# A change to a kernel

A Trainium2 kernel in raw Bass. Each change is traced through the code before it is run; then its result is given, and at the end why.

## The inputs

From the reference program:

~~~python
D_MODEL = 1024
BATCH = 1
SEQ = 256
DEPTH = 2
CTX_LEN = 256
GRID_W = 64
RET_HEADS = 4
RET_DK = 128
RET_DV = 128
RET_W = RET_HEADS * RET_DV
RET_CHUNK = 128
NA_HEADS = 8
NA_DH = 64
NA_W = NA_HEADS * NA_DH
NA_WIN_ROWS = 8
NA_WIN_COLS = 16
NA_ROW_BLOCK = 8
GQA_HEADS = 8
GQA_KV_HEADS = 2
GQA_DH = 64
GQA_W = GQA_HEADS * GQA_DH
GQA_KV_W = GQA_KV_HEADS * GQA_DH
Q_BLOCK = 128
ROPE_THETA = 10000.0
EPS = 1e-6
N_BRANCH = 3
IN_SPLITS = (RET_W, RET_W, RET_W, RET_W, NA_W, NA_W, NA_W, NA_W, GQA_W, GQA_KV_W, GQA_KV_W, GQA_W, N_BRANCH * D_MODEL)
IN_COLS = 4 * RET_W + 4 * NA_W + 2 * GQA_W + 2 * GQA_KV_W + N_BRANCH * D_MODEL
N_MIXERS = 2
N_A = (DEPTH + 1) // 2
N_B = DEPTH // 2
D_FF = 2816
LRU_WIDTH = D_MODEL
LRU_HEADS = 16
LRU_HEAD_DIM = LRU_WIDTH // LRU_HEADS
LRU_C = 8.0
CONV_WIDTH = 4
SG_WIDTH = D_MODEL
SG_HEADS = 8
SG_HEAD_DIM = SG_WIDTH // SG_HEADS
CHUNK = 128
NORM_EPS = 1e-6
_drawn_inputs = setup_inputs
def setup_inputs(seed=0):
    out = dict(first_inputs(seed))
    for name, value in second_inputs(seed + 1).items():
        if name != "x":
            out[name + "_2"] = value
    return out
def setup_inputs(seed=0):
    import zlib
    import numpy as np
    out = dict(_drawn_inputs(seed))
    spreads = {}
    factors = {'norm_w': 2.894,
     'ret_gn_w': 5.487,
     'na_rpb': 8.0,
     'q_norm_w': 8.0,
     'k_norm_w': 8.0,
     'rec_gate_a_b_2': 60.81,
     'rec_gate_x_b_2': 32.919,
     'sg_v_norm_2': 3.601}
    for name, (base, spread) in spreads.items():
        noise = np.random.default_rng([zlib.crc32(name.encode()), seed]).standard_normal(out[name].shape)
        drawn = base * np.exp(spread * noise) if base else spread * noise
        out[name] = jnp.asarray(drawn.astype(out[name].dtype))
    for name, factor in factors.items():
        out[name] = (out[name] * factor).astype(out[name].dtype)
    return out
~~~

## The kernel

This version passes the check below. Parts that the changes do not touch are left out, as marked.

~~~python
from contextlib import ExitStack
import numpy as np
import concourse.bass as bass
from concourse import mybir
F32 = mybir.dt.float32
F32R = mybir.dt.float32r
ALU = mybir.AluOpType
ACT = mybir.ActivationFunctionType
AX_X = mybir.AxisListType.X
P = 128
D = 1024
KC = D // P
SEQ = 256
BOTH = 2 * SEQ
# ... lines 15 to 25 left out
RAW = 6
SPLIT = 3
# ... lines 28 to 36 left out
def tile_order():
    out = [("ada", layer, section, k) for layer, section in ADA_FIRST for k in range(KC)]
    for layer in range(DEPTH):
        ada = [("ada", *section, k) for section in ADA_BESIDE for k in range(KC)] if layer == 0 else []
        slots = list(ADA_SLOTS) if layer == 0 else [0] * len(ADA_SLOTS)
        def beside(tile):
            count = slots.pop(0)
# ... lines 44 to 63 left out
    for layer in range(DEPTH):
# ... lines 65 to 87 left out
        cols = slice(P * n, P * n + P)
        if kind == "ada":
            out[t] = a["ada_w"][layer][P * which[1]:P * which[1] + P, D * n:D * n + D]
        elif kind in ("gq", "gg"):
            out[t] = column_tile(a["w_in"][layer], IN_AT[kind] + GQA_COLS[n])
        elif kind in IN_AT:
# ... lines 94 to 96 left out
        elif kind in ("w_na_o", "w_ret_o"):
# ... lines 98 to 100 left out
        elif kind in ("ffn_g", "ffn_u"):
# ... lines 102 to 172 left out
class Step:
    def __init__(self, kind, n, rows=None, m_spread=None, spread=None, chunks=None, first=None, last=None, units=None, how=None, up_n=None, add_n=None, at=None, b=None, base=None, before=None, bias=None, blocks=None,
                 bn_at=None, br=None, branch=None, c=None, cols=None, dc=None, evac=None, f=None,
                 first_half=None, g=None, gate=None, h=None, half_n=None, hp=None, j=None, job=None, k=None,
                 key_at=None, keys=None, layer=None, live=None, m=None, m_n=None, mixer=None, norm=None,
                 o_use=None, outs=None, part=None, s_use=None, slot=None, sq=None, src=None, t=None,
                 t_use=None, t_uses=None, tile=None, turn=None, u=None, up=None, what=None):
        self.kind, self.n = kind, n
        self.rows, self.m_spread, self.spread = rows, m_spread, spread
        self.chunks, self.first, self.last, self.units, self.how, self.up_n = chunks, first, last, units, how, up_n
        self.add_n, self.at, self.b, self.base = add_n, at, b, base
        self.before, self.bias, self.blocks, self.bn_at = before, bias, blocks, bn_at
        self.br, self.branch, self.c, self.cols = br, branch, c, cols
        self.dc, self.evac, self.f, self.first_half = dc, evac, f, first_half
        self.g, self.gate, self.h, self.half_n = g, gate, h, half_n
        self.hp, self.j, self.job, self.k = hp, j, job, k
        self.key_at, self.keys, self.layer, self.live = key_at, keys, layer, live
        self.m, self.m_n, self.mixer, self.norm = m, m_n, mixer, norm
        self.o_use, self.outs, self.part, self.s_use = o_use, outs, part, s_use
        self.slot, self.sq, self.src, self.t = slot, sq, src, t
        self.t_use, self.t_uses, self.tile, self.turn = t_use, t_uses, tile, turn
        self.u, self.up, self.what = u, up, what
class Schedule:
    def __init__(self):
        self.steps = []
        self.counts = {}
        self.uses = {}
        self.tile = 0
# ... lines 201 to 206 stand in the diff
        n = self.counts.get(kind, 0)
        self.counts[kind] = n + 1
        return n
    def use(self, bank):
        n = self.uses.get(bank, 0)
        self.uses[bank] = n + 1
        return n
    def add(self, kind, **fields):
# ... lines 215 to 220 stand in the diff
    def fill(self, slots=1):
        for _ in range(slots):
# ... lines 223 to 228 stand in the diff
        self.due.append([parts, add_step])
    def turn_due(self):
# ... lines 231 to 237 left out
    def product(self, what, src, n, blocks=KC, parts=(3, 3, 2), **fields):
        kind = TILES[self.tile][0]
        assert kind == what, (kind, what, self.tile)
        first_half = blocks < KC and self.half == 0
        job = Step(kind="job", n=self.use("G"), tile=self.tile, src=src, cols=n, blocks=blocks, what=what,
                   first_half=first_half, half_n=self.count("half") if first_half else None, **fields)
# ... lines 244 to 249 stand in the diff
            at += part
            self.part_done()
            self.fill()
        if blocks == KC:
# ... lines 254 to 257 left out
def schedule_layer(s, layer, h_norm):
    live = BOTH if layer == 0 else SEQ
    blocks = live // P
    groups = []
    first = {"h": h_norm}
    def src():
        return dict(src="h", norm=first.pop("h", None))
    def proj(what, n):
        return s.product(what, n=n, **src())
    def key(name, g):
# ... lines 268 to 289 stand in the diff
            for b in range(blocks):
                x = b < 2
                units.append(Step(kind="unit", n=s.count("unit"), g=g, hp=hp, b=b, keys=BOTH if x else SEQ,
                                  key_at=0 if x else SEQ, bias=x and g.branch == "na"))
        for u in units:
            u.bias_n = s.count("biased") if u.bias else None
            u.last = u is units[-1]
        g.units = units
        g.last_unit = units[-1]
        def slot(i):
            def run():
                if i < len(units):
                    u = units[i]
                    u.s_use = s.use("S")
                    s.add("scores", u=u)
                if 0 <= i - 1 < len(units):
                    u = units[i - 1]
                    u.t_use = s.use("T")
                    s.add("turn_probs", u=u)
                if 0 <= i - 2 < len(units):
                    u = units[i - 2]
                    u.o_use = s.use("O")
                    s.add("values", u=u)
            return run
        slots = [slot(i) for i in range(len(units) + 2)]
# ... lines 315 to 322 stand in the diff
        def decay():
            g.decay = s.add("decay", g=g)
        def slot(j):
            def run():
                cols = live if j >= 2 else SEQ
                st = s.add("ret_scores", g=g, j=j, cols=cols, s_use=s.use("S"))
                g.last_scores = st
            return run
# ... lines 331 to 337 stand in the diff
        key("nk", g)
        value("nv", g)
        query("nq", g)
        gate("ng", g)
        s.drain()
        s.background = softmax_units(g)
    ada = [(section, k) for section in ADA_BESIDE for k in range(KC)] if layer == 0 else []
    slots = list(ADA_SLOTS) if ada else [0] * len(ADA_SLOTS)
    def ada_tiles():
        count = slots.pop(0)
# ... lines 348 to 350 left out
    for h in range(4):
# ... lines 352 to 361 left out
        s.background = retention_units(g)
    merged = {"mg": [None, None]}
    def merge(branch, q, last_out):
        br = ("na", "ret", "gqa").index(branch)
# ... lines 366 to 372 stand in the diff
            s.drain()
        for i, dc in enumerate((2 * q, 2 * q + 1)):
            job = s.product(f"w_{branch}_o", n=live, src=f"o_{branch}", blocks=4, norm=None, parts=None,
                            outs=last_out)
            st = s.add("merge", job=job, dc=dc, br=br, gate=mg[i], cols=live,
                       add_n=s.count("add") if br else None, m_n=s.count("m") if br == 2 else None)
# ... lines 379 to 381 left out
    for q in range(4):
        merge("na", q, na[-1])
    s.drain()
# ... lines 385 to 395 stand in the diff
        def rotate(st):
            rot = s.add("rotate", norm=st, g=g, what=what, m=s.use("M"))
            if what == "key":
# ... lines 399 to 405 stand in the diff
    ada_tiles()
    for c in range(4):
        g = new_group("gqa", c)
        g.kv = kv
        norm_job("gq", g, "query", live)
        gate("gg", g)
# ... lines 412 to 418 stand in the diff
    for q in range(4):
        merge("gqa", q, gqa[-1])
    s.drain()
    norm = new_norm(s, live if layer == 0 else SEQ)
# ... lines 423 to 429 stand in the diff
def ada_tile(s, section, k):
    if k == 0:
        s.section = Step("section", s.count("section"), layer=section[0], c=section[1],
                         t_uses=[s.use("T"), s.use("T")])
# ... lines 434 to 436 left out
    if k == KC - 1:
# ... lines 438 to 440 left out
        def turn():
            done.m = s.use("M")
            s.add("ada_turn", u=done)
        s.later(2, turn)
# ... lines 445 to 462 stand in the diff
               h=s.count("h") if split else None, t_use=s.use("T") if norm.how == "out" else None)
    norm.chunks.append(st)
    return st
def build_schedule():
# ... lines 467 to 471 left out
    ups = [s.add("turn_in", k=k, t_use=s.use("T")) for k in range(KC)]
    s.turn_due()
    norm = new_norm(s, BOTH)
# ... lines 475 to 479 left out
    for layer in range(DEPTH):
        if layer:
            rms(s, norm)
        norm.how, norm.layer = "ada", layer
# ... lines 484 to 486 left out
        norm = schedule_layer(s, layer, norm)
    norm.how, norm.layer = "residual", ("final_norm_w", 0)
    rms(s, norm)
    before, norm = norm, new_norm(s, SEQ, "h", ("ffn1_norm", 0))
    for q in range(KC // 2):
        ups = [normed(s, before, k) for k in (2 * q, 2 * q + 1)]
        follow(s, norm, q, [None] * (2 * q) + ups)
    for layer in range(DEPTH):
        norm = schedule_ffn(s, norm, "h", ("mix_norm", layer))
        mixer = schedule_recurrent if layer == 0 else schedule_spatial
        norm = mixer(s, norm, ("ffn2_norm", layer))
        norm = schedule_ffn(s, norm, *((("h", ("ffn1_norm", 1))) if layer == 0 else ("out", ("final_norm", 0))))
# ... lines 499 to 504 left out
def schedule_ffn(s, norm, how, weight):
    norm.m, norm.rows = s.use("M"), s.count("rows")
    norm.m_spread = s.use("M")
    ffn = s.add("ffn", t=s.tile, norm=norm, job=s.uses["G"], s_use=s.uses["S"])
    s.tile += 3 * FC
    after = new_norm(s, SEQ, how, weight)
    ups = []
    for q in range(KC // 2 + 1):
        if q < KC // 2:
            ups += [s.add("ffn_residual", u=ffn, k=q)] * 2
        if q:
# ... lines 516 to 544 stand in the diff
def schedule_spatial(s, norm, weight):
    turns = []
    def turn(c):
        turns.append(s.add("sg_turn", c=c, t_use=s.use("T")))
    def mix(c):
        s.add("sg_mix", c=c, turn=turns[c], s_use=s.use("S"))
    vnorm = new_norm(s, SEQ, "v", ("sg_v_norm", 0))
    for n in range(KC):
# ... lines 553 to 559 stand in the diff
        job = s.product("sg_u", n=SEQ, src="h", norm=None)
# ... lines 561 to 571 stand in the diff
    return mixer_out(s, "sg_o", 1, weight)
def mixer_out(s, what, mixer, weight):
    norm = new_norm(s, SEQ, "h", weight)
    ups = []
    for n in range(KC):
# ... lines 577 to 583 stand in the diff
        return 3 * i + 4 if i < FC - 1 else 3 * FC - 1
    return (0 if i == 0 else 3 * i - 1) + (which == "u")
def block_kernel(nc, weights, params, consts, tokens, rpb, gate_a, gate_x, spatial, spatial_b, out):
    schedule = build_schedule()
    steps = schedule.steps
    ctx = ExitStack()
    with ctx:
# ... lines 591 to 613 left out
        square = sb("square", [P, 2, BOTH])
# ... lines 615 to 619 left out
        def C_(name):
            at = CONST_AT[name]
            return con[:, at:at + dict(CONSTS)[name]]
# ... lines 623 to 655 left out
        abs_dif = hb("abs_dif", [P, 3 * P])
# ... lines 657 to 662 left out
        sum_sq = scaled[:, 0, :]
# ... lines 664 to 681 left out
        sg_v = sb("sg_v", [P, KC, SEQ], stack=mixer)
        sg_u = sb("sg_u", [P, KC, SEQ], stack=mixer)
        sg_vt = sb("sg_vt", [P, 2, SEQ], stack=mixer)
        ws = sb("ws", [P, KC, P], stack=mixer)
# ... lines 686 to 688 left out
        bank = [ctx.enter_context(nc.psum_tensor(f"bank{i}", [P, 512], F32)) for i in range(8)]
        G, S, T, O, M = bank[0:2], bank[2:4], bank[4:6], bank[6], bank[7]
# ... lines 691 to 700 left out
        par_landed, con_landed, tok_landed = sem("par_landed"), sem("con_landed"), sem("tok_landed")
        set_up_dve, set_up_act, set_up_pool = sem("set_up_dve"), sem("set_up_act"), sem("set_up_pool")
        squared, sq_added = sem("squared"), sem("sq_added")
# ... lines 704 to 724 left out
        mix_zero, mix_landed = sem("mix_zero"), sem("mix_landed")
# ... lines 726 to 729 left out
        v_ready, v_normed, ws_cut = sem("v_ready"), sem("v_normed"), sem("ws_cut")
        mix_step = sem("mix_step")
        rows_stored = sem("rows_stored")
        def evacuated(job):
            return g_free[job.n % 2], job.n // 2 + 1
# ... lines 735 to 740 left out
        def residual_ready(up, k):
            if up.kind == "turn_in":
                return t_out(up.t_use)
            if up.kind in ("gated_residual", "plain_residual"):
# ... lines 745 to 756 stand in the diff
            if which == "q":
                return q_s[:, g.slot, :]
# ... lines 759 to 769 left out
        Q_SCALE = {"na": DH ** -0.5, "ret": 1.0}
        K_SCALE = {"na": 1.0, "ret": float(np.float32(P) ** np.float32(-0.5))}
# ... lines 772 to 778 stand in the diff
            for t in range(RAW):
                sp.dma_start(raw[:, t, :], weights[t, :, :]).then_inc(raw_landed[t], 16)
# ... lines 781 to 794 left out
        def _(pool):
            pool.memset(eps[:, :], EPS).then_inc(set_up_pool, 1)
            pool.memset(neg_half[:, :], -0.5).then_inc(set_up_pool, 1)
            reader = [None, None]
            def bias_step(st):
                g = st.g
                slot = g.c % 2
                if reader[slot] is not None:
                    pool.wait_ge(biased, reader[slot] + 1)
                pool.dma_start(bias[:, slot, :, :], rpb[g.layer, g.c]).then_inc(bias_landed[slot], 16)
                pool.wait_ge(con_landed, 16)
                pool.wait_ge(bias_landed[slot], 16 * (st.n // 2 + 1))
# ... lines 807 to 809 left out
            def decay_step(st):
# ... lines 811 to 813 left out
                pool.affine_select(out=fwd, in_=fwd, compare_op=ALU.is_ge, fill=0.0, base=-P,
                                   pattern=[[1, DECAY]], channel_multiplier=-1).then_inc(decay_cut, 1)
                pool.affine_select(out=bwd, in_=bwd, compare_op=ALU.is_ge, fill=0.0, base=P,
                                   pattern=[[-1, DECAY]], channel_multiplier=1).then_inc(decay_cut, 1)
# ... lines 818 to 825 left out
            def rotate_step(st):
                pool.wait_ge(m_free, st.norm.spread.m + 1)
                dst = g_buf(st.g, "k" if st.what == "key" else "q")
                pool.tensor_tensor(head_rows[:, st.n % 2, 0:SEQ], dst[:, 0:SEQ], C_("cos"), ALU.mult).then_inc(cos_ready, 1)
            def merge_step(st):
                if st.br == 0:
                    return
# ... lines 833 to 842 stand in the diff
                    .then_inc(rstd_rows, 1)
            def rms_step(st):
                row_rstd_of(st.norm.m, st.norm.cols // P)
# ... lines 846 to 852 stand in the diff
                if st.add_n:
                    pool.wait_ge(sq_added, st.add_n)
                pool.tensor_tensor(sum_sq[:, 0:n], sum_sq[:, 0:n], square_of(st), ALU.add).then_inc(sq_added, 1)
            def ffn_step(st):
# ... lines 857 to 865 left out
                scale_silu(0)
                scale_silu(1)
# ... lines 868 to 873 stand in the diff
                pool.wait_ge(h_lo_ready, st.norm.chunks[KC - 1].h + 1)
                if st.n == 0:
                    pool.memset(gate_w[:, :, :, :], 0.0).then_inc(mix_zero, 1)
                    pool.wait_ge(mix_zero, 1)
                    for i, w in enumerate((gate_a, gate_x)):
                        halves = w.rearrange("(n two) i j -> two i n j", two=2)
                        for j in range(2):
                            at = slice(DH * j, DH * j + DH)
                            pool.dma_start(gate_w[at, i, :, at], halves[j]).then_inc(mix_landed, 16)
                else:
                    pool.dma_start(ws[:, :, :], spatial.rearrange("h p q -> p h q")).then_inc(mix_landed, 16)
                    rows = spatial_b.rearrange("h p -> (h p)").partition_broadcast(P)
                    pool.dma_start(ws_b[:, :, :].rearrange("p h q -> p (h q)"), rows).then_inc(mix_landed, 16)
            def rec_gates_step(st):
                pool.wait_ge(*s_out(st.s_use))
                v = g_x[:, st.c, :]
                pool.tensor_tensor(v, v, r_conv[:, st.c, :], ALU.mult).then_inc(gated_ready, 1)
            def rec_root_step(st):
                pool.wait_ge(root_out, st.n + 1)
                pool.wait_ge(gated_ready, st.n + 1)
# ... lines 894 to 900 stand in the diff
                    reader[st.u.g.c % 2] = st.u.bias_n
                if st.kind in run:
                    run[st.kind](st)
        @block.scalar
        def _(act):
            act.dma_start(par[:, :], params).then_inc(par_landed, 16)
            act.dma_start(con[:, :], consts).then_inc(con_landed, 16)
# ... lines 908 to 911 left out
            nc.scalar.activation(c_silu[:, :, 0], P_("c"), ACT.Silu).then_inc(set_up_act, 1)
            nc.scalar.activation(c_silu[:, :, 1], P_("c_ctx"), ACT.Silu).then_inc(set_up_act, 1)
            act.wait_ge(set_up_act, 2)
            nc.scalar.activation(c_split[:, :, 0:2], c_silu[:, :, :], ACT.Copy).then_inc(set_up_act, 1)
            nc.scalar.activation(log_g[:, 0, :], P_("decay"), ACT.Exp).then_inc(set_up_act, 1)
            nc.scalar.activation(lam[:, 0, :], P_("rec_lambda"), ACT.Abs).then_inc(set_up_act, 1)
            act.wait_ge(set_up_act, 5)
            nc.scalar.activation(lam[:, 1, :], lam[:, 0, :], ACT.Exp, scale=-1.0).then_inc(set_up_act, 1)
# ... lines 920 to 928 stand in the diff
            def ada_rows_step(st):
                u = st.u
                if u.n:
                    act.wait_ge(m_full, last["section"].m + 1)
                last["section"] = u
                for j, use in enumerate(u.t_uses):
                    if j == 0:
                        act.wait_ge(t_full, use + 1)
                    else:
                        act.wait_ge(tile_used, u.tile + 1)
                    nc.scalar.activation(ada_rows[u.n >= len(ADA_FIRST)][:, 512 * j:512 * j + 512], T[use % 2][0:4, :], ACT.Copy)\
                        .then_inc(t_free[use % 2], 1)
            def split(t, r, t_static=None):
                base = 0 if r is None else r * RAW
                act.wait_ge(raw_landed[t % RAW], 16 * (t // RAW + 1) if r is None else r * 16 + 16 * (t // RAW + 1))
                if t >= SPLIT:
                    act.wait_ge(tile_used, base + (t - SPLIT + 1))
                nc.scalar.activation(w_hi[:, t % SPLIT, :], raw[:, t % RAW, :], ACT.Copy).then_inc(hi_ready, 1)
            def turn_in_step(st):
                if st.k % 2:
                    return
                act.wait_ge(t_full, st.t_use + 1)
# ... lines 951 to 958 stand in the diff
                    .then_inc(squared, 1)
            def split_x_step(st):
                act.wait_ge(*residual_ready(st.up, st.k))
# ... lines 962 to 989 left out
            def gate_step(st):
                act.wait_ge(*complete(st.job))
                if last["gate"] is not None:
                    act.wait_ge(*evacuated(last["gate"].job))
# ... lines 994 to 996 left out
            def merge_gate_step(st):
                act.wait_ge(*complete(st.job))
                if st.before is not None:
                    act.wait_ge(*evacuated(st.before.job))
                nc.scalar.activation(merge_tanh[:, st.slot, 0:st.cols], G[st.job.n % 2][:, 0:st.cols], ACT.Tanh,
                                     scale=0.5).then_inc(g_free[st.job.n % 2], 1)
            def merge_step(st):
                if st.br < 2:
                    return
                act.wait_ge(added, st.add_n + 1)
                nc.scalar.activation(m_hi[:, st.dc, 0:st.cols], m[:, st.dc, 0:st.cols], ACT.Copy, scale=0.5)\
                    .then_inc(m_hi_ready, 1)
            def scores_step(st):
                u = st.u
                act.wait_ge(max_ready, u.n + 1)
                nc.scalar.activation(probs[:, u.n % 2, 0:u.keys], S[u.s_use % 2][:, 0:u.keys], ACT.Exp,
                                     bias=row_stat[:, 0, u.n % 4:u.n % 4 + 1],
                                     accum_out=row_stat[:, 1, u.n % 4:u.n % 4 + 1]).then_inc(s_free[u.s_use % 2], 1)
# ... lines 1015 to 1019 left out
            def turn_out_step(st):
                g = st.g
                act.wait_ge(m_free, st.m + 1)
                nc.scalar.activation(o_hi[o_of(g.branch)][:, g.c, 0:g.live], gated[:, 0:g.live], ACT.Copy)\
                    .then_inc(o_hi_ready, 1)
            def decay_step(st):
                g = st.g
# ... lines 1027 to 1032 stand in the diff
                lg = lambda kind, i: log_g[:, kind, i:i + 1]
                nc.scalar.activation(decay_s[:, 0, :], abs_dif[:, :], ACT.Exp, scale=lg(0, f)).then_inc(decay_exp, 1)
                nc.scalar.activation(decay_s[:, 1, :], abs_dif[:, :], ACT.Exp, scale=lg(0, b)).then_inc(decay_exp, 1)
# ... lines 1036 to 1079 left out
            def rec_gates_step(st):
                act.wait_ge(s_full, st.s_use + 1)
# ... lines 1082 to 1085 left out
                nc.scalar.activation(g_x[:, st.c, :], b[:, SEQ:BOTH], ACT.Sigmoid, bias=par[:, at_x:at_x + 1])\
                    .then_inc(s_free[st.s_use % 2], 1)
# ... lines 1088 to 1101 left out
            def rec_out_step(st):
                act.wait_ge(*evacuated(y_jobs[st.c]))
                nc.scalar.activation(y_act[:, st.c, :], y_act[:, st.c, :], ACT.Gelu_apprx_tanh).then_inc(y_ready, 1)
                mix_split(st.c, st.n)
# ... lines 1106 to 1116 stand in the diff
            def sg_turn_step(st):
                act.wait_ge(t_full, st.t_use + 1)
# ... lines 1119 to 1122 left out
            run = {"split": split_step, "ada_rows": ada_rows_step, "turn_in": turn_in_step, "square": square_step,
                   "normed": normed_step, "evacuate": evacuate_step, "value_rows": value_rows_step,
                   "gate": gate_step, "merge_gate": merge_gate_step, "merge": merge_step, "scores": scores_step,
# ... lines 1126 to 1132 stand in the diff
                    run[st.kind](st)
        @block.vector
        def _(dve):
            dve.memset(lam[:, 2, 0:1], 1.0).then_inc(set_up_dve, 1)
            dve.wait_ge(set_up_act, 4)
# ... lines 1138 to 1145 left out
            dve.wait_ge(set_up_act, 7)
# ... lines 1147 to 1151 left out
            def split(t, r=None):
                base = 0 if r is None else r * RAW
                dve.wait_ge(hi_ready, base + (t + 1))
# ... lines 1155 to 1161 left out
            def ada_turn_step(st):
# ... lines 1163 to 1167 left out
                dve.tensor_tensor(ada[:, u.layer, KC * u.c:KC * u.c + KC, :],
                                  M[:, 0:2 * KC].rearrange("p (k j) -> p k j", j=2), b, ALU.add).then_inc(m_free, 1)
# ... lines 1170 to 1178 left out
            def rms_step(st):
# ... lines 1180 to 1182 left out
                dve.tensor_copy(rstd_of(norm), M[:, 0:norm.cols]).then_inc(m_free, 1)
            def mean_rows_of(m, rows, n):
# ... lines 1185 to 1187 left out
                dve.tensor_scalar(row_mean[:, 0:n], M[:, 0:n], EPS, None, ALU.add).then_inc(m_free, 1)
            def split_x_step(st):
                k = st.k
                dve.wait_ge(*residual_ready(st.up, k))
# ... lines 1192 to 1203 left out
            def sg_v_step(st):
                scaled_product(st, sg_v[:, st.c, :], st.norm)
            def sg_u_step(st):
                scaled_product(st, sg_u[:, st.c, :])
# ... lines 1208 to 1257 left out
            def merge_step(st):
# ... lines 1259 to 1272 left out
            def gated_residual_step(st):
                dve.wait_ge(*complete(st.job))
                halves = range(2 if st.cols == BOTH else 1)
# ... lines 1276 to 1360 left out
            def rotate_step(st):
# ... lines 1362 to 1367 left out
            def ffn_step(st):
                f, t0 = st.n, st.t
                def gate(i, r=None):
                    cnt, up = (0, 0) if r is None else (r * 2, r * 6)
# ... lines 1372 to 1376 left out
                def mult(i, r=None):
                    cnt, up = (0, 0) if r is None else (r * 2, r * 6)
# ... lines 1379 to 1455 left out
            def rec_out_step(st):
# ... lines 1457 to 1464 left out
            def spatial_weights_step(st):
                for i in range(2):
                    dve.wait_ge(t_full, st.t_uses[i] + 1)
                    dve.tensor_copy(ws_t[:, 4 * i:4 * i + 4, :],
                                    T[st.t_uses[i] % 2][:, :].rearrange("p (h d) -> p h d", h=4))\
                        .then_inc(t_free[st.t_uses[i] % 2], 1)
# ... lines 1471 to 1499 left out
        def _(pe):
            ident = C_("ident")
            def three(dst, w, hi, lo, start, stop, shared=False):
                slot, blk = w
# ... lines 1504 to 1507 left out
            def product_step(st):
# ... lines 1509 to 1517 left out
                for i in range(st.at, st.at + st.part):
                    if job.src == "h":
                        if job.norm:
                            pe.wait_ge(h_lo_ready, job.norm.chunks[i].h + 1)
# ... lines 1522 to 1538 left out
            def ada_tile_step(st):
                u, k, slot = st.u, st.k, st.tile % SPLIT
                pe.wait_ge(lo_ready, st.tile + 1)
                if k == 0:
                    pe.wait_ge(set_up_dve, 2)
                    for use in u.t_uses:
                        pe.wait_ge(t_free[use % 2], use // 2)
# ... lines 1546 to 1552 left out
            def ada_turn_step(st):
                u = st.u
                for use in u.t_uses:
                    pe.wait_ge(*t_out(use))
# ... lines 1557 to 1564 left out
            def turn_in_step(st):
                pe.wait_ge(con_landed, 16)
# ... lines 1567 to 1572 left out
            def rms_step(st):
                norm_mean(st.norm)
# ... lines 1575 to 1587 stand in the diff
                pe.wait_ge(m_free, norm.m_spread)
                for b in range(norm.cols // P):
                    ins = nc.tensor.matmul(M[:, P * b:P * b + P], row_rstd[:, b:b + 1].to_broadcast([P, P]), ident,
# ... lines 1591 to 1601 left out
            def value_turn_step(st):
                pe.wait_ge(*evacuated(st.evac.job))
# ... lines 1604 to 1607 left out
            def scores_step(st):
                u = st.u
                g = u.g
                if g.branch == "na":
                    pe.wait_ge(*evacuated(g.k_job.job))
                    pe.wait_ge(*evacuated(g.q_job.job))
                else:
                    pe.wait_ge(rot_done, g.q_rot.n + 1)
                if u.s_use >= 2:
                    pe.wait_ge(s_free[u.s_use % 2], u.s_use // 2)
# ... lines 1618 to 1621 left out
            def turn_probs_step(st):
                u = st.u
                pe.wait_ge(*s_out(u.s_use))
# ... lines 1625 to 1630 left out
            def values_step(st):
# ... lines 1632 to 1638 left out
                blocks = list(key_blocks(u))
# ... lines 1640 to 1651 left out
            def ret_scores_step(st):
                g = st.g
                pe.wait_ge(*evacuated(g.k_job.job))
                pe.wait_ge(*evacuated(g.q_job.job))
                if st.s_use >= 2:
                    pe.wait_ge(s_free[st.s_use % 2], st.s_use // 2)
# ... lines 1658 to 1687 left out
            def rotate_step(st):
# ... lines 1689 to 1692 left out
            def ffn_step(st):
                f, t0, norm = st.n, st.t, st.norm
                def up(i, which, r=None, first=False):
                    t = t0 + ffn_tile(which, i)
                    base, cnt = (0, 0) if r is None else (r * 6, r * 2)
# ... lines 1698 to 1709 left out
                def down(i, r=None, last=False):
                    t = t0 + ffn_tile("o", i)
                    base, cnt = (0, 0) if r is None else (r * 6, r * 2)
# ... lines 1713 to 1743 left out
            def spatial_weights_step(st):
                pe.wait_ge(ws_cut, 1)
                pe.wait_ge(ffn_added, 4 * 3)
                for i in range(2):
                    u = st.t_uses[i]
                    pe.wait_ge(t_free[u % 2], u // 2)
                    for h in range(4):
                        ins = nc.tensor.transpose(T[u % 2][:, P * h:P * h + P], ws[:, 4 * i + h, :], ident)
                    ins.then_inc(t_full, 1)
            def sg_turn_step(st):
# ... lines 1754 to 1775 left out
def kernel(**inputs):
# ... lines 1777 to 1792 left out
    args = [nc.dram_tensor(f"in_{n}", v.shape, F32, kind="ExternalInput").ap() for n, v in arrays.items()]
    args.append(nc.dram_tensor("out", (SEQ, D), F32, kind="ExternalOutput").ap())
# ... lines 1795 to 1797 left out
~~~

## The check

Each version is built for the chip and then run in the instruction-level simulator with its race detector on. The run must end, and the outputs must be finite and agree with the reference within bounds. A version can fail by a data race, a semaphore race, a deadlock, NaN or inf, wrong values, a read of memory that it has not written, or a refusal by the build. The simulator fills memory that was never written with NaN and refuses most reads of bytes that still belong to an earlier tile.

## Change 1, to the kernel above

~~~diff
--- before.py
+++ after.py
@@ -201,6 +201,7 @@
         self.half = 0
         self.background = []
         self.due = []
+        self.lagged = []
         self.section = None
         self.bn = 0
     def count(self, kind):
@@ -215,6 +216,13 @@
         step = Step(kind=kind, n=self.count(kind), **fields)
         self.steps.append(step)
         return step
+    def add_after_split(self, kind, **fields):
+        step = Step(kind=kind, n=self.count(kind), **fields)
+        self.lagged.append(step)
+        return step
+    def flush(self):
+        self.steps += self.lagged
+        self.lagged = []
     def split_ahead(self, t):
         if t + AHEAD < NT:
             self.add("split", t=t + AHEAD)
@@ -223,6 +231,8 @@
             if self.background:
                 self.background.pop(0)()
     def drain(self):
+        if self.background:
+            self.flush()
         while self.background:
             self.fill()
     def later(self, parts, add_step):
@@ -244,6 +254,7 @@
         base = 0 if blocks == KC else 4 * self.half
         if base == 0:
             self.split_ahead(self.tile)
+        self.flush()
         at = 0
         for part in (parts if blocks == KC else (2, 2)):
             self.add("product", job=job, at=at, part=part, base=base)
@@ -268,22 +279,24 @@
         g.k_job = s_add_evac(proj(name, BOTH), "key", g)
     def value(name, g):
         job = proj(name, BOTH)
-        g.v_evac = s.add("value_rows", job=job, g=g)
+        g.v_evac = s.add_after_split("value_rows", job=job, g=g)
         def turn():
             g.v_turn = s.add("value_turn", evac=g.v_evac, g=g, m=s.use("M"))
         s.later(1, turn)
     def query(name, g):
         g.q_job = s_add_evac(proj(name, live), "query", g)
     def s_add_evac(job, what, g):
-        return s.add("evacuate", job=job, what=what, g=g)
+        return s.add_after_split("evacuate", job=job, what=what, g=g)
     def gate(name, g):
         job = proj(name, live)
-        g.gate = s.add("gate", job=job, g=g, cols=live)
+        g.gate = s.add_after_split("gate", job=job, g=g, cols=live)
     def new_group(branch, c):
         g = Step(kind="group", n=s.count("group"), branch=branch, c=c, layer=layer, live=live, blocks=blocks)
         g.slot = g.n % 2
         groups.append(g)
         return g
+    def rest():
+        pass
     def softmax_units(g):
         units = []
         for hp in range(2):
@@ -315,8 +328,6 @@
         if len(units) < 8:
             slots = [x for run in slots[:-2] for x in (run, rest)] + slots[-2:]
         return slots + [rest, lambda: turn_out(g)]
-    def rest():
-        pass
     def turn_out(g):
         g.out = s.add("turn_out", g=g, m=s.use("M"))
     def retention_units(g):
@@ -331,7 +342,7 @@
         def out():
             g.ret_out = s.add("ret_out", g=g, o_use=s.use("O"), bn_at=s.bn)
             s.bn += 2 * blocks + 1
-        return [decay] + [slot(j) for j in range(4)] + [out, rest, lambda: turn_out(g)]
+        return [decay] + [slot(j) for j in range(4)] + [out, rest, rest, rest, lambda: turn_out(g)]
     for c in range(4):
         g = new_group("na", c)
         g.bias = s.add("bias", g=g)
@@ -366,7 +377,7 @@
         mg = []
         for dc in (2 * q, 2 * q + 1):
             job = proj("mg", live)
-            mg.append(s.add("merge_gate", job=job, slot=dc % 2, before=merged["mg"][dc % 2], cols=live))
+            mg.append(s.add_after_split("merge_gate", job=job, slot=dc % 2, before=merged["mg"][dc % 2], cols=live))
             if branch == "na":
                 ada_tiles()
         if branch == "gqa":
@@ -385,11 +396,11 @@
     kv = new_group("gqa_kv", 0)
     def norm_job(name, g, what, n):
         job = proj(name, n)
-        evac = s.add("head_evacuate", job=job, what=what, g=g, cols=n)
+        evac = s.add_after_split("head_evacuate", job=job, what=what, g=g, cols=n)
         def norm():
             st = s.add("head_norm", job=job, what=what, g=g, cols=n, m=s.use("M"), evac=evac,
                        rows=s.count("rows"))
-            s.later(1, lambda: spread(st))
+            s.later(2 if layer else 1, lambda: spread(st))
         def spread(st):
             st.spread = s.add("head_spread", norm=st, g=g, what=what, cols=n, m=s.use("M"))
             s.later(1, lambda: rotate(st))
@@ -399,7 +410,7 @@
                 g.k_rot = rot
             else:
                 g.q_rot = rot
-        s.later(1, norm)
+        s.later(2 if layer else 1, norm)
     norm_job("gk", kv, "key", BOTH)
     ada_tiles()
     value("gv", kv)
@@ -412,7 +423,7 @@
         for q in {0: [], 1: [0], 2: [1], 3: [2]}[c]:
             merge("ret", q, ret[-1])
         s.drain()
-        s.background = softmax_units(g)
+        s.background = [rest, rest] * (c == 0) + softmax_units(g)
         if c == 3:
             merge("ret", 3, ret[-1])
     gqa = [g for g in groups if g.branch == "gqa"]
@@ -423,7 +434,7 @@
     for dc in range(KC):
         job = s.product("w_out", n=live, src="m", norm=None)
         up = s.add("gated_residual", job=job, dc=dc, layer=layer, cols=live)
-        square(s, norm, dc, 1, up)
+        square(s, norm, dc, 1, up, after_split=True)
     if layer == 0:
         norm.cols = BOTH
     return norm
@@ -445,18 +456,24 @@
 def new_norm(s, cols, how=None, weight=None):
     return Step("norm", s.count("norm"), cols=cols, how=how, layer=weight, units=[], chunks=[])
 def rms(s, norm):
+    s.flush()
     norm.m, norm.rows = s.use("M"), s.count("rows")
     s.add("rms", norm=norm)
     norm.m_spread = s.use("M")
-def square(s, norm, k, chunks, up):
-    st = s.add("square", norm=norm, k=k, blocks=chunks, up=up, first=not norm.units,
-               add_n=s.count("sq_add") if norm.units else None)
+def square(s, norm, k, chunks, up, after_split=False):
+    add = s.add_after_split if after_split else s.add
+    last = k + chunks == KC
+    i = len(norm.units)
+    st = add("square", norm=norm, k=k, blocks=chunks, up=up, first=i == 0, last=last, slot=i % 2,
+             before=norm.units[i - 2] if i >= 3 else None,
+             add_n=s.count("sq_add") if i and not last else None)
     norm.units.append(st)
-def follow(s, norm, q, ups):
+def follow(s, norm, q, ups, after_split=False):
     if norm.how == "h":
         for k in (2 * q, 2 * q + 1):
-            norm.chunks.append(s.add("split_x", norm=norm, k=k, up=ups[k], h=s.count("h")))
-    square(s, norm, 2 * q, 2, ups[2 * q + 1])
+            add = s.add_after_split if after_split else s.add
+            norm.chunks.append(add("split_x", norm=norm, k=k, up=ups[k], h=s.count("h")))
+    square(s, norm, 2 * q, 2, ups[2 * q + 1], after_split)
 def normed(s, norm, k):
     split = norm.how == "ada"
     st = s.add("normed", norm=norm, k=k, f=s.count("f") if split or norm.how == "out" else None,
@@ -516,29 +533,30 @@
             follow(s, after, q - 1, ups)
     return after
 def schedule_recurrent(s, norm, weight):
+    def gates(c):
+        return lambda: s.add("rec_gates", c=c, s_use=s.use("S"))
     for n in range(KC):
         job = s.product("rec_r", n=SEQ, src="h", norm=norm if n == 0 else None)
         if n == 0:
             rms(s, norm)
         s.add("conv", job=job, c=n, norm=norm)
-        if n >= 1:
-            s.add("rec_gates", c=n - 1, s_use=s.use("S"))
-    s.add("rec_gates", c=KC - 1, s_use=s.use("S"))
+        s.later(2, gates(n))
     for n in range(KC):
         job = s.product("rec_y", n=SEQ, src="h", norm=None)
         s.add("rec_y", job=job, c=n)
         if n < 4:
-            s.add("rec_decay", c=2 * n)
-            s.add("rec_decay", c=2 * n + 1)
+            s.add_after_split("rec_decay", c=2 * n)
+            s.add_after_split("rec_decay", c=2 * n + 1)
         if n == 4:
             for c in range(KC):
-                s.add("rec_root", c=c)
+                s.add_after_split("rec_root", c=c)
         if n >= 4:
             for c in (2 * n - 8, 2 * n - 7):
-                s.add("rec_scan", c=c)
+                s.add_after_split("rec_scan", c=c)
         if n >= 5:
             for c in (2 * n - 10, 2 * n - 9):
-                s.add("rec_out", c=c)
+                s.add_after_split("rec_out", c=c)
+    s.flush()
     for c in (6, 7):
         s.add("rec_out", c=c)
     return mixer_out(s, "rec_o", 0, weight)
@@ -553,7 +571,9 @@
         job = s.product("sg_v", n=SEQ, src="h", norm=norm if n == 0 else None)
         if n == 0:
             rms(s, norm)
-        square(s, vnorm, n, 1, s.add("sg_v", job=job, c=n, norm=norm))
+        s.add("sg_v", job=job, c=n, norm=norm)
+        up = s.add_after_split("sg_gelu", c=n)
+        square(s, vnorm, n, 1, up, after_split=True)
         if n == 4:
             s.add("spatial_weights", t_uses=[s.use("T"), s.use("T")])
     for n in range(KC):
@@ -561,11 +581,13 @@
         if n == 0:
             rms(s, vnorm)
         s.add("sg_u", job=job, c=n)
+        s.add_after_split("sg_u_gelu", job=job, c=n)
         normed(s, vnorm, n)
         if n >= 1:
             turn(n - 1)
         if n >= 2:
             mix(n - 2)
+    s.flush()
     turn(KC - 1)
     mix(KC - 2)
     mix(KC - 1)
@@ -577,7 +599,7 @@
         job = s.product(what, n=SEQ, src="mix", norm=None, mixer=mixer)
         ups.append(s.add("plain_residual", job=job, dc=n))
         if n % 2:
-            follow(s, norm, n // 2, ups)
+            follow(s, norm, n // 2, ups, after_split=n < KC - 1)
     return norm
 def ffn_tile(which, i):
     if which == "o":
@@ -745,12 +767,12 @@
                 return evacuated(up.job)
             if up.kind == "normed":
                 return renormed, k + 1
-            if up.kind == "sg_v":
+            if up.kind == "sg_gelu":
                 return v_rows, up.c + 1
             return ffn_added, up.n + 1
         def square_of(st):
             n = st.blocks * st.norm.cols
-            return sum_sq[:, 0:n] if st.first else square[:, st.add_n % 2, 0:n]
+            return sum_sq[:, 0:n] if st.first else square[:, st.slot, 0:n]
         def rstd_of(norm):
             return scaled[:, 1, 0:SEQ] if norm.how == "v" else rstd[:, 0:norm.cols]
         def g_buf(g, which):
@@ -772,7 +794,7 @@
         DECAY = 3 * P
         ffn_bank = [M, T[0], T[1], O]
         y_jobs = [st.job for st in steps if st.kind == "rec_y"]
-        u_jobs = [st.job for st in steps if st.kind == "sg_u"]
+        v_jobs = [st.job for st in steps if st.kind == "sg_v"]
         block = ctx.enter_context(nc.Block())
         @block.sync
         def _(sp):
@@ -833,10 +855,6 @@
                 pool.wait_ge(*evacuated(st.job))
                 v = m[:, st.dc, 0:st.cols]
                 pool.tensor_tensor(v, v, branch_sum[:, st.dc % 2, 0:st.cols], ALU.add).then_inc(added, 1)
-            def spatial_weights_step(st):
-                pool.wait_ge(mix_landed, 6 * 16)
-                pool.affine_select(out=ws[:, :, :], in_=ws[:, :, :], compare_op=ALU.is_ge, fill=0.0, base=0,
-                                   pattern=[[0, KC], [-1, P]], channel_multiplier=1).then_inc(ws_cut, 1)
             def row_rstd_of(m, n):
                 pool.wait_ge(m_free, m + 1)
                 pool.tensor_tensor(row_rstd[:, 0:n], row_mean[:, 0:n], neg_half[:, 0:1].to_broadcast([P, n]), ALU.pow)\
@@ -846,7 +864,7 @@
             def head_norm_step(st):
                 row_rstd_of(st.m, 2 * st.cols // P)
             def square_step(st):
-                if st.first:
+                if st.first or st.last:
                     return
                 pool.wait_ge(squared, st.n + 1)
                 n = st.blocks * st.norm.cols
@@ -868,6 +886,10 @@
                 with pool.Fori(0, (FC - 2) // 2) as r:
                     scale_silu(2, r)
                     scale_silu(3, r)
+                if f == 2:
+                    pool.wait_ge(mix_landed, 6 * 16)
+                    pool.affine_select(out=ws[:, :, :], in_=ws[:, :, :], compare_op=ALU.is_ge, fill=0.0, base=0,
+                                       pattern=[[0, KC], [-1, P]], channel_multiplier=1).then_inc(ws_cut, 1)
             def mixer_parameters(st):
                 if st.n % 2:
                     return
@@ -894,7 +916,7 @@
                 v = g_x[:, st.c, :]
                 pool.tensor_tensor(v, v, th[:, st.c, :], ALU.mult).then_inc(bx_ready, 1)
             run = {"square": square_step, "rms": rms_step, "head_norm": head_norm_step, "bias": bias_step, "decay": decay_step, "ret_out": ret_out_step,
-                   "rotate": rotate_step, "merge": merge_step, "spatial_weights": spatial_weights_step,
+                   "rotate": rotate_step, "merge": merge_step,
                    "ffn": ffn_step, "rec_gates": rec_gates_step, "rec_root": rec_root_step}
             for st in steps:
                 if st.kind == "scores" and st.u.bias:
@@ -920,9 +942,6 @@
             act.wait_ge(set_up_act, 6)
             act.wait_ge(set_up_dve, 1)
             nc.scalar.activation(lam[:, 0, :], lam[:, 1, :], ACT.Ln, bias=lam[:, 2, 0:1]).then_inc(set_up_act, 1)
-            act.wait_ge(con_landed, 16)
-            nc.scalar.activation(abs_dif[:, :], C_("dif"), ACT.Abs).then_inc(set_up_act, 1)
-            act.wait_ge(set_up_pool, 1)
             last = {"gate": None, "decay": None}
             def split_step(st):
                 split(st.t, None)
@@ -951,8 +970,8 @@
                 nc.scalar.activation(x[:, st.k, :], T[st.t_use % 2][:, :], ACT.Copy).then_inc(t_free[st.t_use % 2], 1)
             def square_step(st):
                 act.wait_ge(*residual_ready(st.up, st.k))
-                if st.add_n is not None and st.add_n >= 2:
-                    act.wait_ge(sq_added, st.add_n - 1)
+                if st.before is not None:
+                    act.wait_ge(sq_added, st.before.add_n + 1)
                 c, n = st.norm.cols, st.blocks
                 src = sg_v[:, st.k:st.k + n, :] if st.norm.how == "v" else x[:, st.k:st.k + n, 0:c]
                 nc.scalar.activation(square_of(st).rearrange("p (a b) -> p a b", a=n), src, ACT.Square)\
@@ -1027,6 +1046,9 @@
                 if last["decay"] is not None:
                     act.wait_ge(*s_out(last["decay"].last_scores.s_use))
                 last["decay"] = g
+                if st.n == 0:
+                    act.wait_ge(con_landed, 16)
+                    nc.scalar.activation(abs_dif[:, :], C_("dif"), ACT.Abs).then_inc(set_up_act, 1)
                 f, b = g.layer * 8 + g.c, g.layer * 8 + 4 + g.c
                 act.wait_ge(set_up_dve, 5)
                 act.wait_ge(set_up_act, 8)
@@ -1106,11 +1128,11 @@
             def mix_split(c, n):
                 act.wait_ge(mix_ready, n + 1)
                 nc.scalar.activation(mix_hi[:, c, :], mix_t[:, n % 2, :], ACT.Copy).then_inc(mix_hi_ready, 1)
-            def sg_v_step(st):
-                act.wait_ge(*evacuated(st.job))
+            def sg_gelu_step(st):
+                act.wait_ge(*evacuated(v_jobs[st.c]))
                 v = sg_v[:, st.c, :]
                 nc.scalar.activation(v, v, ACT.Gelu_apprx_tanh).then_inc(v_rows, 1)
-            def sg_u_step(st):
+            def sg_u_gelu_step(st):
                 act.wait_ge(*evacuated(st.job))
                 v = sg_u[:, st.c, :]
                 nc.scalar.activation(v, v, ACT.Gelu_apprx_tanh).then_inc(u_ready, 1)
@@ -1126,7 +1148,7 @@
                    "turn_probs": turn_probs_step, "turn_out": turn_out_step, "decay": decay_step,
                    "head_evacuate": head_evacuate_step, "ffn": ffn_step,
                    "rec_gates": rec_gates_step, "split_x": split_x_step, "rec_decay": rec_decay_step, "rec_root": rec_root_step,
-                   "rec_out": rec_out_step, "sg_v": sg_v_step, "sg_u": sg_u_step, "sg_turn": sg_turn_step,
+                   "rec_out": rec_out_step, "sg_gelu": sg_gelu_step, "sg_u_gelu": sg_u_gelu_step, "sg_turn": sg_turn_step,
                    "sg_mix": sg_mix_step}
             for st in steps:
                 if st.kind in run:
@@ -1575,13 +1597,15 @@
                 norm_spread(st.norm)
             def norm_mean(norm):
                 c, halves = norm.cols, norm.units[0].blocks
-                pe.wait_ge(sq_added, norm.units[-1].add_n + 1)
+                pe.wait_ge(sq_added, norm.units[-2].add_n + 1)
+                pe.wait_ge(squared, norm.units[-1].n + 1)
+                squares = [v[:, c * j:c * j + c] for v in (sum_sq, square_of(norm.units[-1])) for j in range(halves)]
                 if norm.m:
                     pe.wait_ge(m_free, norm.m)
                 for b in range(c // P):
-                    for j in range(halves):
-                        ins = nc.tensor.matmul(M[:, b:b + 1], sum_sq[:, c * j + P * b:c * j + P * b + P], C_("ones"),
-                                               start=(j == 0), stop=(j == halves - 1))
+                    for v in squares:
+                        ins = nc.tensor.matmul(M[:, b:b + 1], v[:, P * b:P * b + P], C_("ones"),
+                                               start=v is squares[0], stop=v is squares[-1])
                 ins.then_inc(m_full, 1)
             def norm_spread(norm):
                 pe.wait_ge(rstd_rows, norm.rows + 1)
~~~

### Trace

1. Hunks in order.
- `Schedule` gains `lagged`, `add_after_split` and `flush`. `product` flushes after `split_ahead`; `drain` flushes if background exists.
- `value_rows`, `evacuate`, `gate`, `merge_gate` and `head_evacuate` become lagged. `rest` moves up.
- Retention slots gain two rests. Head norm delays become 2 in layer 1. Two rests go before GQA group 0.
- `square`: new `last`, `slot`, `before`; the last unit is not added. `follow` and the `w_out` squares may lag; `rms` flushes.
- Recurrent: `rec_gates` is due two parts later; decay, root, scan and out lag. Spatial: new kinds `sg_gelu` and `sg_u_gelu`.
- `residual_ready`, `square_of`, and `v_jobs` replacing `u_jobs`.
- Pool: the `ws` mask moves into ffn 2; the last square is skipped.
- ACT: `abs_dif` moves to decay 0, and `wait_ge(set_up_pool, 1)` goes. The square wait is changed. PE `norm_mean` reads `sum_sq` plus the last square.

2. Can a lagged evacuation starve a G bank? Job k is evacuated by a step in `lagged`; `product` for k+1 runs `self.flush()` before its first `add("product")`. Job k+2 reuses bank k%2. For jobs 0, 1, 2: evac 0 stands before the parts of job 1, evac 1 before those of job 2, and job 2 needs only evac 0. The 4-block halves call `product` too, so they also flush. No G wait points forward.

3. Can a due or background step come before its lagged producer? `value_turn` is due one part later, hence after the flush of the next product. Each fill follows a part. `drain` flushes before filling; with an empty background it adds no consumer. The drain before `softmax_units(g)` leaves `gate` lagged only if nothing was pending, and the next product flushes it before the first unit. `ada_tiles` after `norm_job("gk")` may place ada steps before the evac. The body of `ada_tile` is partly left out; its printed `ada_rows` waits are `t_full`, `m_full` and `tile_used`, none of which depends on the G evacuation that is still lagged. A part count inside the left-out lines cannot be checked.

4. GQA in layer 1: norm at 2 parts, spread at 4, rotate at 5. For gk: gv gives parts 1 to 3, gq gives 4 and 5, so `k_rot` is issued inside gq. For gq of c=0: gate gives 3 parts, then `softmax_units` is installed. The next product's part 1 gives spread and consumes a rest; part 2 gives rotate and consumes a rest; part 3 runs `scores`, whose PE wait is `rot_done, g.q_rot.n + 1`. So the rotate stands one part ahead. For c=1, `merge("ret", 0)` adds `mg` products before the units are installed. Layer 0 needs three parts, all in gate. The gk spread (part 4) also comes before gq's own norm (part 8), so `row_rstd` is not replaced in between.

5. Square buffers. Eight units: i=0 goes to `sum_sq`; i=1 to slot 1; i=2 to slot 0; i=3 to slot 1 with `before=units[1]`; i=7 to slot 1 with `before=units[5]`. ACT waits `sq_added >= before.add_n + 1`, which covers Pool's read. Four units: i=3 waits for `units[1]`. Pool adds 1..6 (or 1..2), and `units[-2].add_n` exists in both cases. `last` is `k + chunks == KC`: 7+1 and 6+2 are both 8. The `squared` wait uses `n`, given at creation; do lagged squares keep that order? In `mixer_out` q=0..2 lag and flush at the next product, and q=3 is immediate with the list empty. Order is kept.

6. Slot 1 of one norm is read by PE; the next norm's i=1 overwrites it with no direct wait. Its `residual_ready` passes through DVE, which needs either a later PE job or an rstd copied from M after the mean. The Trainium skill's TensorE page says matmuls complete in program order, so a later job's completion covers the mean. For the final norm, `normed` depends on the rstd, itself after the mean. For `vnorm`, `sg_v` scales by that rstd first. The overwrite is ordered.

7. `norm_mean`: with blocks=2, cols=256, `squares` holds four slices of 256; with blocks=1, cols=512, two of 512. `v is squares[0]` compares stored objects, so start and stop fall once per column. Each column's group finishes before the next starts, so clearing the bank's bits harms no sum; the PSUM page says data stays. All squares count exactly once.

8. Every `rms` follows a flush, and the last `w_out` square is flushed there. `schedule_ffn` has no flush, but its incoming squares are immediate at the end. The lagged `vnorm` unit 7 is flushed by product `sg_u` 0. No PE wait stands before an unemitted square.

9. Recurrent: gates(0) fires at part 2 of `rec_r` 1; gates(3) within `rec_r` 4; gates(7) at part 2 of `rec_y` 0, before decay 0,1 flush at `rec_y` 1. Root is queued after decay 6,7; scans 0,1 follow root; out 0,1 comes at n=5. Tail: `s.flush()` puts scan 6,7 and out 4,5 before out 6,7. DVE `rec_y` 4 stands before scans 0,1, so PE's `rec_y` 6 is not held by them.

10. Spatial: DVE `sg_v`, then `sg_gelu` waits `evacuated(v_jobs[c])`, and `v_rows` reaches c+1, matching `residual_ready`. `sg_u_gelu` n is flushed at product n+1; mix(0) is issued at n=2, after gelu 0. The last gelu is flushed before turn 7. Whether a left-out line still names `u_jobs` cannot be seen; the printed `sg_u` code uses `st.job`.

11. `ws_cut`: Pool issues four gate DMAs at ffn 0 and two at ffn 2, so 6*16 is reachable, provided `mixer_parameters` is called earlier in the step; the call and `f` are in lines left out. The wait on `mix_landed` precedes `affine_select`, after Pool's loop. PE still waits `ws_cut, 1` in `spatial_weights`.

12. Set-up counts: silu 1, 2; c_split 3; Exp 4; Abs 5; Exp 6; Ln 7; `abs_dif` 8. Decay 0 issues it before its own wait for 8, after `con_landed`. DVE's printed waits need 4 and 7. The removed `set_up_pool` wait guards `eps`, written by Pool; no printed ACT instruction reads `eps`, and the printed mean adds the immediate `EPS`. No consumer loses its guard in the printed lines.

13. Retention has ten slots now; twelve parts of the next four projections, or the drain, consume them, and `s.use("M")` is still taken when `turn_out` runs. M order equals step order.

14. Weighing: no certain fault appears. Remaining doubt lies in left-out readers of `eps`, `u_jobs` and the body of `ada_tile`. The riskiest new access is PE's direct read of the last square. It is closed by `pe.wait_ge(squared, norm.units[-1].n + 1)`, and its reuse by the residual chain through PE. The forecast is a pass.

Verdict before the run: it passes the check (chance of passing: 82 in 100).

### Result

The version passed the check.

## Why change 1 passed

A near version deadlocked:

~~~text
DeadlockException: Deadlock detected!
simulate(): machine quiescent with 19 timeline(s) still parked — deadlock:
  core 0 I-10465: parked on SemWait { wait: SyncWait { sync_type: semaphore, id: 107, ant_name: Some("lo_ready"), wait_mode: sem_ge_imm, wait_value: Some(133), wait_reg: None }, receive_overhead_ns: 12 }
  core 0 I-1637: parked on SemWait { wait: SyncWait { sync_type: semaphore, id: 129, ant_name: Some("sq_added"), wait_mode: sem_ge_imm, wait_value: Some(7), wait_reg: None }, receive_overhead_ns: 8 }
[cut]
~~~

From that version to this one:

~~~diff
--- before.py
+++ after.py
@@ -463,6 +463,9 @@
 def square(s, norm, k, chunks, up, after_split=False):
     add = s.add_after_split if after_split else s.add
-    st = add("square", norm=norm, k=k, blocks=chunks, up=up, first=not norm.units, last=k + chunks == KC,
-             add_n=s.count("sq_add") if norm.units else None)
+    last = k + chunks == KC
+    i = len(norm.units)
+    st = add("square", norm=norm, k=k, blocks=chunks, up=up, first=i == 0, last=last, slot=i % 2,
+             before=norm.units[i - 2] if i >= 3 else None,
+             add_n=s.count("sq_add") if i and not last else None)
     norm.units.append(st)
 def follow(s, norm, q, ups, after_split=False):
@@ -770,5 +773,5 @@
         def square_of(st):
             n = st.blocks * st.norm.cols
-            return sum_sq[:, 0:n] if st.first else square[:, st.add_n % 2, 0:n]
+            return sum_sq[:, 0:n] if st.first else square[:, st.slot, 0:n]
         def rstd_of(norm):
             return scaled[:, 1, 0:SEQ] if norm.how == "v" else rstd[:, 0:norm.cols]
@@ -968,6 +971,6 @@
             def square_step(st):
                 act.wait_ge(*residual_ready(st.up, st.k))
-                if st.add_n is not None and st.add_n >= 2:
-                    act.wait_ge(sq_added, st.add_n - 1)
+                if st.before is not None:
+                    act.wait_ge(sq_added, st.before.add_n + 1)
                 c, n = st.norm.cols, st.blocks
                 src = sg_v[:, st.k:st.k + n, :] if st.norm.how == "v" else x[:, st.k:st.k + n, 0:c]
~~~

The change makes Pool skip each norm's last square: `if st.first or st.last: return`. That square therefore never increments `sq_added`, and the count behind `add_n` must skip it too. The line that keeps this right is `add_n=s.count("sq_add") if i and not last else None`. Eight units take six numbers and Pool makes six additions; four units take two of each. Every later norm's waits stay reachable. The rule comes from the code: `sq_added` is one running count across all norms.

The near version numbered the last unit as well. If its first norm has eight units, the numbers run 0 to 6 but only six increments come. The next norm's first added square then has number 7, so Pool's `pool.wait_ge(sq_added, st.add_n)` wants 7. The unit after it has number 8, and ACT's old `st.add_n - 1` also wants 7. The message shows a wait for `sq_added` 7. It names no engine, so it is likely one of these two. The parked `lo_ready` 133 likely follows, since weight splits queue behind the stopped ACT.

With no number on the last square, its buffer and reuse wait need another source: `slot=i % 2` and `before=norm.units[i - 2] if i >= 3 else None`. PE reads that square directly, guarded by `squared`.

On a chip. No chip run of this version is shown, and a pass in the simulator leaves that open.

The trace in hindsight. The forecast was right. Step 5 decided most of it. It gives slots 1, 0, 1 for units 1, 2 and 3, `before` as unit 5 for unit 7, and additions for units 1 to 6 or 1 to 2; all recount correctly. It stays inside one norm, though. It never says that `add_n` runs on across norms and must match Pool's total, which is the point the near version broke. Step 7 closes the sum, and step 6 the reuse of the last square. 

Steps 3, 10, 11 and 12 left doubts on unprinted lines: the body of `ada_tile`, readers of `u_jobs`, the `mixer_parameters` call and readers of `eps`. The pass settles them for the simulator only. Step 13's "twelve parts" also rests on left-out lines.

To carry over. When one engine stops incrementing a running semaphore for some steps, recount the issued numbers against the increments past the first group into the next, and re-derive any buffer slot or reuse wait that used those numbers.
